# A change to a kernel

A Trainium2 kernel in raw Bass. Each change is traced through the code before it is run; then its result is given, and at the end why.

## The inputs

From the reference program:

~~~python
D_MODEL = 1024
BATCH = 1
SEQ = 256
DEPTH = 2
N_A_LAYERS = DEPTH // 2
N_B_LAYERS = DEPTH - N_A_LAYERS
EPS = 1e-6
NEG_INF = -1e30
GDN_QK_HEADS = 8
GDN_V_HEADS = 16
GDN_HEAD_DIM = 128
GDN_QK_DIM = GDN_QK_HEADS * GDN_HEAD_DIM
GDN_V_DIM = GDN_V_HEADS * GDN_HEAD_DIM
GDN_CONV_DIM = 2 * GDN_QK_DIM + GDN_V_DIM
GDN_IN_DIM = GDN_CONV_DIM + GDN_V_DIM + 2 * GDN_V_HEADS
GDN_CONV_WIDTH = 4
GDN_CHUNK = 64
SWA_Q_HEADS = 16
SWA_KV_HEADS = 4
SWA_GROUP = SWA_Q_HEADS // SWA_KV_HEADS
SWA_HEAD_DIM = 64
SWA_WINDOW = 128
SWA_BLOCK = 128
REL_BUCKETS = 32
REL_MAX_DISTANCE = 128
D_FF = 2816
FFN_CONV_WIDTH = 3
DEPTH_2 = 1
CHUNK = 64
Q_BLOCK = 128
GLA_HEADS = 4
GLA_DK = 128
GLA_DV = 256
GLA_LOWRANK = 16
GLA_GATE_TEMP = 16.0
MLA_HEADS = 8
MLA_Q_LORA = 384
MLA_KV_LORA = 256
MLA_NOPE = 128
MLA_ROPE = 64
MLA_V = 128
ROPE_THETA = 10000.0
D_FF_2 = ((8 * D_MODEL // 3 + 255) // 256) * 256
NORM_EPS = 1e-6
D_IN = sum(IN_SPLITS)
GLA_WIDTH = GLA_HEADS * GLA_DV
def setup_inputs(seed=0):
    out = dict(first_inputs(seed))
    for name, value in second_inputs(seed + 1).items():
        if name != "x":
            out[name + "_2"] = value
    return out
def setup_inputs(seed=0):
    import zlib
    import numpy as np
    out = dict(_drawn_inputs(seed))
    spreads = {}
    factors = {'kv_norm_w': 6.245,
     'b_norm_w': 8.0,
     'b_sinks': 15.092,
     'gla_norm_2': 27.816,
     'q_norm_2': 8.0,
     'kv_norm_2': 8.0,
     'b_gate_2': 8.0,
     'post_mix_norm_2': 3.307,
     'pre_ffn_norm_2': 3.408,
     'post_ffn_norm_2': 49.477,
     'b_a2_2': 3.87}
    for name, (base, spread) in spreads.items():
        noise = np.random.default_rng([zlib.crc32(name.encode()), seed]).standard_normal(out[name].shape)
        drawn = base * np.exp(spread * noise) if base else spread * noise
        out[name] = jnp.asarray(drawn.astype(out[name].dtype))
    for name, factor in factors.items():
        out[name] = (out[name] * factor).astype(out[name].dtype)
    return out
~~~

## The kernel

This version passes the check below. Parts that the changes do not touch are left out, as marked.

~~~python
from contextlib import ExitStack
import numpy as np
import concourse.bass as bass
from concourse import mybir
F32 = mybir.dt.float32
F32R = mybir.dt.float32r
I32 = mybir.dt.int32
ALU = mybir.AluOpType
ACT = mybir.ActivationFunctionType
AX = mybir.AxisListType
P = 128
SEQ, NT = 256, 2
# ... lines 13 to 22 left out
GH, GDV = 4, 256
# ... lines 24 to 30 left out
BASE, _n = {}, 0
for _name, _count in PLAN:
    BASE[_name] = _n
# ... lines 34 to 58 left out
def build(nc, x, stream, cols, tabs, rows, w_a2, rel_table, positions, out, band_scratch):
    with ExitStack() as ctx:
# ... lines 61 to 64 left out
        def sems(stage, names):
            return Named(**{n: sem(f"{stage}_{n}") for n in names.split()})
# ... lines 67 to 83 left out
        area = sb("area", [P, AREA])
# ... lines 85 to 93 left out
        ps = [ctx.enter_context(nc.psum_tensor(f"bank{b}", [P, 512], F32)) for b in range(6)]
# ... lines 95 to 104 left out
        hi_ready, lo_ready, unit_done = sem("hi_ready"), sem("lo_ready"), sem("unit_done")
# ... lines 106 to 110 left out
        def round_unit(act, n):
            act.wait_ge(landed[n.s], 16 * n.q + 16)
            if not n.first:
                act.wait_ge(unit_done, n.u - RING + 1)
# ... lines 115 to 119 left out
        def refill(act, n):
            k = n if isinstance(n, Named) else unit(n)
            if isinstance(k.u, int) and k.u + RING >= UNITS:
                return
            round_unit(act, Named(u=k.u + RING, q=k.q + 1, s=k.s, first=False))
# ... lines 125 to 128 left out
        def weights_still(pe, n, outs, kts, xs, split=None, on_the_way=None):
            pe.wait_ge(lo_ready, n.u + 1)
            i = 0
            for o in outs:
                for k in range(kts):
                    if split:
                        pe.wait_ge(TR.lo, split(k | 1))
# ... lines 136 to 141 left out
            mm.then_inc(unit_done, 1)
        def tokens_still(pe, n, banks, slots, width, ah, al, first, last, halves_first=False, bank_done=None):
            pe.wait_ge(lo_ready, n.u + 1)
            halves = len(banks[0])
            order = [(t, h) for t in range(NT) for h in range(halves)]
            if halves_first:
                order = [(t, h) for h in range(halves) for t in range(NT)]
# ... lines 149 to 157 left out
            mm.then_inc(unit_done, 1)
# ... lines 159 to 177 left out
        root_tmp = sb("root_tmp", [P, 32])
# ... lines 179 to 196 left out
        TR = sems("turn", "turned hi lo")
# ... lines 198 to 214 left out
        def hi_of(act, key, copy, k):
            name, slot = TURNS[key][copy]
            act.wait_ge(TR.turned, TB[key].turned + k // 2 + 1)
            if copy:
                act.wait_ge(TR.lo, split_of(key, copy - 1)(k | 1))
            act.activation(xhi[:, slot + k, :], turn_bank(key, k // 2)[:, k % 2 * SEQ:k % 2 * SEQ + SEQ],
                           ACT.Copy, scale=weight_of(name, k)).then_inc(TR.hi, 1)
        def lo_of(dve, key, copy, k):
            name, slot = TURNS[key][copy]
            dve.wait_ge(TR.hi, split_of(key, copy)(k | 1))
            dve.scalar_tensor_tensor(xlo[:, slot + k, :], turn_bank(key, k // 2)[:, k % 2 * SEQ:k % 2 * SEQ + SEQ],
                                     weight_of(name, k), xhi[:, slot + k, :].bitcast(F32), ALU.mult,
                                     ALU.subtract).then_inc(TR.lo, 1)
        NORMS = {k: i for i, k in enumerate(["a", "ffn0", "b", "ffn1", "final", "mix", "post_mix",
                                             "ffn2", "post_ffn"])}
        squares, rescaled = sem("squares"), sem("rescaled")
# ... lines 231 to 236 left out
        def square(act, key, i, src, junk):
            c = 8 * NORMS[key] + i
            act.activation(junk, src, ACT.Square, accum_out=stat[:, c:c + 1]).then_inc(squares, 1)
        def root_dve(dve, key, pad, done=None, first=None):
            b, n = 8 * NORMS[key], NORMS[key]
            y, w, tmp = root_of(key), pad[:, 0:2], pad[:, 2:4]
            dve.wait_ge(squares, 4 * n + 4)
# ... lines 244 to 282 left out
        def raw_dve(dve, key, last_unit):
            for n, (t, h, cols) in enumerate(BANKS):
                if n < 3:
                    dve.wait_ge(RS.bank, 3 * RAW[key] + n + 1)
                else:
                    for k in range(4):
                        lo_of(dve, key, 0, k)
                    dve.wait_ge(unit_done, last_unit + 1)
# ... lines 291 to 293 left out
        def turn_pair(pe, key, pair):
# ... lines 295 to 299 left out
            mm.then_inc(TR.turned, 1)
        def last_two_still(pe, units, slots, ah, al, order=BANKS, next_key=None):
            for i, (t, h, cols) in enumerate(order):
# ... lines 303 to 306 left out
                for n, slot in zip(units, slots):
                    pe.wait_ge(lo_ready, n.u + 1)
                    mm = three(ACC[t][h], ah[:, slot, tok], al[:, slot, tok], whi[:, n.s, cols], wlo[:, n.s, cols],
                               False, n is units[1])
                    if i == 3:
                        mm.then_inc(unit_done, 1)
                if i < 3:
                    mm.then_inc(RS.bank, 1)
        def two_still(pe, key, units, outs):
# ... lines 316 to 320 left out
            for k in range(KD):
                if k in (2, 3):
                    turn_pair(pe, key, k)
                pe.wait_ge(TR.lo, split_of(key)(k))
                for n, o in zip(units, outs):
# ... lines 326 to 328 left out
                    if k == KD - 1:
                        mm.then_inc(unit_done, 1)
# ... lines 331 to 336 left out
        FS = sems("ffn", "scaled first tap conv silu act hi lo")
# ... lines 338 to 348 left out
        def ffn_pe(pe, f, conv, next_key=None):
# ... lines 350 to 357 left out
            def down(j, i, first=False):
                pe.wait_ge(s.lo, before + j + 4 * i + 1)
# ... lines 360 to 377 left out
            pe.wait_ge(s.lo, before + NF)
            last_two_still(pe, [ffn_unit(f, j, 0, "down") for j in (NF - 2, NF - 1)], [(NF - 2) % 4, (NF - 1) % 4], fhi, flo,
                           BANKS if conv else HALVES, next_key)
        def ffn_act(act, f, conv, beside=None):
            s, before = FS, NF * f
            def tile_of(j, i):
                tile, p = j + 4 * i, j % 2
                for half, (what, dst) in enumerate((("gate", ffn_g), ("val", ffn_v))):
# ... lines 386 to 394 left out
                    elif half == 0:
# ... lines 396 to 401 left out
                if j >= 4:
                    act.wait_ge(unit_done, ffn_unit(f, j - 4, i, "down").u + 1)
                act.activation(fhi[:, j % 4, :], ffn_a[:, p, :], ACT.Copy).then_inc(s.hi, 1)
# ... lines 405 to 423 left out
        def ffn_dve(dve, f, conv):
            s, key, before = FS, FKEY[f], NF * f
            def scaled(j, i, half, what):
                bank = ps[4 + j % 2 * 2 + half][:, 0:SEQ]
                dve.wait_ge(unit_done, ffn_unit(f, j, i, what).u + 1)
                dve.tensor_tensor(bank, bank, rbc[:], ALU.mult).then_inc(s.scaled, 1)
            def tile_of(j, i):
# ... lines 431 to 455 left out
                dve.wait_ge(s.hi, before + tile + 1)
                dve.tensor_tensor(flo[:, j % 4, :], ffn_a[:, p, :], fhi[:, j % 4, :].bitcast(F32),
                                  ALU.subtract).then_inc(s.lo, 1)
# ... lines 459 to 466 left out
        CV = sems("conv", "root bcast root_copied scaled first tap conv silu square turned copied_k")
# ... lines 468 to 470 left out
        MU, _o = carve(_o, 32, P)
        DA, _o = carve(_o, 32, P)
        cy, _o = carve(_o, 2, SEQ)
        csq, _o = carve(_o, P)
# ... lines 475 to 481 left out
        UD = W.rearrange("p a b -> p (a b)").rearrange("p (m c) -> p m c", m=32)
# ... lines 483 to 502 left out
        def gates_copy(act):
            act.wait_ge(unit_done, BASE["ba"] + 1)
# ... lines 505 to 511 left out
        def gates_act(act):
            act.wait_ge(GT.absx, 2)
            act.activation(gate_part(0), gs(BETA), ACT.Exp)
            act_link(act.activation(gs(TMP2), gs(TMP), ACT.Abs))
            act_link(act.activation(gs(TMP2), gs(TMP2), ACT.Exp, scale=-1.0))
# ... lines 517 to 539 left out
        def turn_block(pe, c):
# ... lines 541 to 543 left out
            elif 3 <= c < 11:
                pe.wait_ge(CV.copied_k, c - 2)
            elif 11 <= c < 14:
# ... lines 547 to 549 left out
            mm.then_inc(CV.turned, 1)
# ... lines 551 to 584 left out
        def conv_scaled(dve, b):
            dve.wait_ge(unit_done, (BASE["qk"] + b if b < 16 else BASE["v"] + b - 16) + 1)
# ... lines 587 to 613 left out
        def sum_squares(act, b):
            act.wait_ge(CV.turned, b + 1)
            for t in range(NT):
                if b or t:
                    act.wait_ge(CV.square, 2 * b + t)
                c = SSQ * 32 + t * 16 + b
                act.activation(csq, turn_bank_of(b)[:, t * P:t * P + P], ACT.Square,
                               accum_out=gsc[:, c:c + 1]).then_inc(CV.square, 1)
        def qk_act(act):
            for b in range(16):
# ... lines 624 to 630 left out
                if b >= 3:
                    sum_squares(act, b - 3)
# ... lines 633 to 665 left out
        def qk_dve(dve):
            dve.wait_ge(CV.root_copied, 1)
            conv_scaled(dve, 0)
            for b in range(16):
# ... lines 670 to 684 left out
                    dve.tensor_tensor(gsc[:, DEC * 32:DEC * 32 + 32], ps[7][:, 32:64],
                                      gsc[:, GC * 32:GC * 32 + 32], ALU.subtract)
                    dve.tensor_scalar(gs(NGC), gs(GC), -1.0, None, ALU.mult).then_inc(GT.cum_copied, 1)
                if 0 < b < 15:
# ... lines 689 to 695 stand in the diff
                pe.wait_ge(DN.mat, g - 1)
            else:
                pe.wait_ge(CV.square, 26 + 2 * g)
            for t in range(NT):
# ... lines 700 to 703 left out
        def decay_sums(pe, g):
# ... lines 705 to 707 left out
            elif g:
# ... lines 709 to 719 left out
        def z_pe(pe):
            def z_half(u, t):
# ... lines 722 to 727 left out
                if t:
                    mm.then_inc(unit_done, 1)
# ... lines 730 to 732 left out
            for g in range(8):
# ... lines 734 to 738 left out
                elif g < 7:
                    z_half((g + 1) // 2, (g + 1) % 2)
            for u in range(4, 16):
                if u == 4:
                    pe.wait_ge(CV.square, 32)
                elif u % 4 == 0:
                    pe.wait_ge(DN.z_silu, 2 * (u // 4) - 2)
                for t in range(NT):
                    z_half(u, t)
        def z_act(act):
            act.wait_ge(GT.cum_copied, 1)
            def decays(g):
                act.wait_ge(DN.sums, g + 1)
                for i in range(4):
                    ins = act.activation(DA[:, 4 * g + i, :], ps[6 + g % 2][:, i * P:i * P + P], ACT.Exp,
                                         bias=scalar(NGC, i // 2, 2 * g + i % 2))
                ins.then_inc(DN.decay, 1)
            def diagonals(half, blocks):
                act.wait_ge(DN.m_made, 4 * half + 4)
                ms = slice(16 * half, 16 * half + 16)
# ... lines 759 to 766 stand in the diff
            act.activation(gs(NEGC), gs(EGC), ACT.Copy, scale=-1.0).then_inc(DN.exps, 1)
            refill(act, BASE["z"])
            for g in range(1, 8):
                decays(g)
                if g in (1, 2):
                    sum_squares(act, 13 + g)
                if g in (4, 6):
                    refill(act, BASE["z"] + g // 2 - 1)
# ... lines 775 to 782 stand in the diff
                refill(act, BASE["z"] + u)
                if u == 4:
                    act.wait_ge(DN.w_made, 1)
                    act.activation(TN[0:32, :, 32:64], ones[0:32, 0:32].unsqueeze(1).broadcast_to([32, 32, 32]), ACT.Copy,
# ... lines 787 to 799 stand in the diff
            dve.wait_ge(DN.roots, 1)
            for g in range(8):
                bank = ps[4 + g % 2]
                dve.wait_ge(DN.products, g + 1)
                dve.wait_ge(DN.decay, g + 1)
                for i in range(4):
                    t, m = i // 2, 4 * g + i
                    ins = dve.scalar_tensor_tensor(MU[:, m, :], bank[:, t * 256:t * 256 + P], scalar(TMP, t, 2 * g + i % 2),
                                                   DA[:, m, :], ALU.mult, ALU.mult)
                ins.then_inc(DN.m_made, 1)
                if g == 7:
                    for b in (2, 3):
                        own = slice(32 * b, 32 * b + 32)
                        dve.wait_ge(DN.m_made, 8)
                        dve.tensor_copy(MD[own, 16:32, :], MU[own, 16:32, own]).then_inc(DN.d_made, 1)
# ... lines 815 to 825 left out
                tmp = outer[:, 0:n * j].rearrange("p (a b) -> p a b", a=n)
                dve_link(dve.tensor_tensor(tmp, W[:, j + 1:32, j:j + 1].broadcast_to([P, n, j]),
                                           T[:, j:j + 1, 0:j].broadcast_to([P, n, j]), ALU.mult))
                dve_link(dve.tensor_tensor(T[:, j + 1:32, 0:j], T[:, j + 1:32, 0:j], tmp, ALU.add))
            dve.wait_ge(DN.cleared, 1)
# ... lines 831 to 836 stand in the diff
            return ps[(5, 7)[g % 2]]
        def pair_at(n, lag):
            return (n - lag) // 4 if n >= lag and (n - lag) % 4 == 0 and (n - lag) // 4 < 8 else None
        def tile_at(n):
            return (n // 8, n % 8) if n < 32 else (None, None)
        def delta_pe(pe):
            def v_half(c, half):
                n = unit(BASE["v"] + c)
                if half == 0:
                    if c < 2:
                        pe.wait_ge(DN.z_silu, 6)
                    else:
                        pe.wait_ge(CV.conv, 16 + c - 1)
                    if c >= 8 and c % 2 == 0:
                        pe.wait_ge(DN.rooted, (c - 8) // 2 + 1)
# ... lines 852 to 856 left out
                if half:
                    mm.then_inc(unit_done, 1)
            def wout_half(k, t):
                n, tok = unit(BASE["wout"] + k), slice(t * P, t * P + P)
                pe.wait_ge(lo_ready, n.u + 1)
                pe.wait_ge(DN.lo, k // 2 + 1)
# ... lines 863 to 866 left out
                if t:
                    mm.then_inc(unit_done, 1)
            def v_turn(g):
# ... lines 870 to 872 left out
                else:
                    pe.wait_ge(DN.z_silu, 8)
# ... lines 875 to 878 left out
            def tiles(q, i):
                bank, ms = ps[0], range(8 * q, 8 * q + 8)
                if i == 0:
                    if q:
# ... lines 883 to 896 stand in the diff
                        pe.matmul(bank[64:96, c], p3, MU[96:128, m, 96:128], start=True, stop=True)
                        mm = pe.matmul(bank[0:32, c], p, MU[32:64, m, 32:64], start=True, stop=True)
                if i == 5:
                    pe.wait_ge(DN.tile_copied, 7 * q + 5)
# ... lines 901 to 906 stand in the diff
                                       start=True, stop=True)
                mm.then_inc(DN.tile, 1)
            def first_values(g):
                pe.wait_ge(DN.tile_copied, 7 * (g // 2) + 7)
# ... lines 911 to 913 left out
                else:
                    pe.wait_ge(DN.vn2, g)
                for r in range(2):
                    mm = pe.matmul(ps[4][:, r * P:r * P + P], MU[:, 4 * g + r, :], values_of(g)[:, 0, r, :], start=True, stop=True)
                mm.then_inc(DN.vn1p, 1)
            def state(g):
                pe.wait_ge(DN.vn1, 2 * g + 1)
                if g:
                    pe.wait_ge(DN.qs, g)
                pe.matmul(ps[6][:, 0:SEQ], K1[:, g, :], VN_STATE[:], start=True, stop=True).then_inc(DN.s1p, 1)
            def state_products(g):
                pe.wait_ge(DN.s1, g + 1)
                pe.matmul(ps[6][:, 0:SEQ], QK[:, g, P:SEQ], S1[:], start=True, stop=True)
                pe.matmul(ps[6][:, SEQ:512], QK[:, 8 + g, P:SEQ], S1[:], start=True, stop=True).then_inc(DN.kqs, 1)
                pe.wait_ge(DN.vn1, 2 * g + 2)
                if g >= 2:
                    pe.wait_ge(DN.lo, g - 1)
                for r in range(2):
# ... lines 932 to 937 stand in the diff
                mm.then_inc(DN.vn2p, 1)
            def second_out(g):
                pe.wait_ge(DN.vn2, g + 1)
                for r in range(2):
                    mm = pe.matmul(o_bank(g)[:, SEQ + r * P:SEQ + r * P + P], DA[:, 4 * g + 2 + r, :],
                                   VN_OUT[:, r * P:r * P + P], start=True, stop=True)
                mm.then_inc(DN.o2p, 1)
            def turn(g):
                pe.wait_ge(DN.gated, g + 1)
# ... lines 947 to 949 left out
                mm.then_inc(DN.turned, 1)
            for n in range(46):
                if n < 32:
                    v_half(n // 2, n % 2)
                elif n < 36:
                    if n == 32:
                        pe.wait_ge(CV.conv, 31)
                        pe.wait_ge(DN.tile_copied, 28)
                        pe.wait_ge(DN.rooted, 5)
# ... lines 959 to 966 left out
                for lag, stage in ((12, second_out), (8, first_values), (16, turn), (9, state), (5, v_turn),
                                   (10, state_products), (11, second_values)):
                    g = pair_at(n, lag)
                    if g is not None:
                        stage(g)
                q, i = tile_at(n)
                if i in (0, 2, 5, 7):
                    tiles(q, i)
            pe.wait_ge(DN.lo, 8)
            last_two_still(pe, [unit(BASE["wout"] + k) for k in (14, 15)], [slot_of(14), slot_of(15)], xhi, xlo, next_key="ffn0")
        def delta_act(act):
            def first_values(g):
                act.wait_ge(DN.vn1p, g + 1)
                for i, dst in ((V1D, VN_STATE), (RK2B, VN_OUT)):
# ... lines 981 to 983 left out
                    ins.then_inc(DN.vn1, 1)
            def state(g):
                act.wait_ge(DN.s1p, g + 1)
                if g:
                    act.wait_ge(DN.o, g)
                act.activation(S1[:], ps[6][:, 0:SEQ], ACT.Copy).then_inc(DN.s1, 1)
            def query_states(g):
                act.wait_ge(DN.r2, g + 1)
# ... lines 992 to 994 left out
                ins.then_inc(DN.qs, 1)
            def second_values(g):
                act.wait_ge(DN.vn2p, g + 1)
                for r in range(2):
                    ins = act.activation(VN_OUT[:, r * P:r * P + P], ps[4][:, r * P:r * P + P], ACT.Copy,
                                         scale=scalar(RK2B, 1, 2 * g + r))
                ins.then_inc(DN.vn2, 1)
            def copy_v(g):
                act.wait_ge(DN.v_turned, g + 1)
                if 0 < g < 7:
                    act.wait_ge(DN.r2, g)
                src = ps[3][:].rearrange("p (r t c) -> p r t c", r=2, t=NT)
                for t in range(NT):
                    ins = act.activation(values_of(g)[:, t], src[:, :, t, :], ACT.Copy, scale=key_scalar(NK, t, g))
                ins.then_inc(DN.v_copied, 1)
            def squares_of(g):
                act.wait_ge(DN.o, g + 1)
                for i in range(4):
                    if g or i:
                        act.wait_ge(DN.squares, 4 * g + i)
                    act.activation(csq, o_bank(g)[:, i * P:i * P + P], ACT.Square,
                                   accum_out=scalar(OSS, i // 2, 2 * g + i % 2)).then_inc(DN.squares, 1)
            def split(g):
                act.wait_ge(DN.turned, g + 1)
                if g == 4:
                    act.wait_ge(unit_done, BASE["wout"])
                s = slot_of(2 * g)
                act.activation(xhi[:, s:s + 2, :].rearrange("p a b -> p (a b)"), o_bank(g)[:], ACT.Copy,
                               scale=colv("out_norm")).then_inc(DN.hi, 1)
# ... lines 1024 to 1045 stand in the diff
                if n % 2 == 0 and 2 <= n <= 32:
                    conv_finish(act, 16 + c - 1)
                    refill(act, BASE["v"] + c - 1)
                if n >= 35:
# ... lines 1050 to 1052 left out
        def delta_dve(dve):
            dve.wait_ge(IN.band_out, 16)
            def second_out(g):
                dve.wait_ge(DN.o2p, g + 1)
                dve.wait_ge(DN.qs, g + 1)
                o = o_bank(g)[:, SEQ:512]
                dve.tensor_tensor(o, o, S1[:], ALU.add).then_inc(DN.o, 1)
            def rest_of_values(g):
                dve.wait_ge(DN.kqs, g + 1)
                for r in range(2):
                    ins = dve.scalar_tensor_tensor(VN_STATE[:, r * P:r * P + P], ps[6][:, r * P:r * P + P],
                                                   scalar(NEGC, 1, 2 * g + r), values_of(g)[:, 1, r, :], ALU.mult, ALU.add)
# ... lines 1065 to 1075 stand in the diff
                dve_link(ins)
                dve_link(dve.tensor_scalar(y.bitcast(I32), w.bitcast(I32), -0.5,
                                           float(0x5F3759DF - 0x400000 - 0x40000000), ALU.mult, ALU.add))
                for i in range(3):
                    dve_link(dve.tensor_tensor(tmp, w, y, ALU.mult))
# ... lines 1081 to 1084 left out
                ins.then_inc(DN.rooted, 1)
                dve.wait_ge(DN.rooted, g + 1)
# ... lines 1087 to 1089 left out
            def gate(g):
                if g:
                    dve.wait_ge(DN.turned, g)
# ... lines 1093 to 1097 left out
                ins.then_inc(DN.gated, 1)
            def split(g):
                dve.wait_ge(DN.hi, g + 1)
                s = slot_of(2 * g)
                dve.scalar_tensor_tensor(xlo[:, s:s + 2, :].rearrange("p a b -> p (a b)"), o_bank(g)[:], colv("out_norm"),
                                         xhi[:, s:s + 2, :].rearrange("p a b -> p (a b)").bitcast(F32),
                                         ALU.mult, ALU.subtract).then_inc(DN.lo, 1)
            def tile_copy(q, i):
                dve.wait_ge(DN.tile, 4 * q + (2, 4)[i == 7])
                ms = slice(8 * q, 8 * q + 8)
                def copy(dst, rows, cols, n):
                    src = ps[0][rows, cols].rearrange("p (m c) -> p m c", c=n)
                    dve.tensor_copy(dst, src).then_inc(DN.tile_copied, 1)
                if i == 2:
                    copy(TN[32:64, ms, 0:32], slice(32, 64), slice(256, 512), 32)
                    copy(MU[0:32, ms, 32:64], slice(0, 32), slice(256, 512), 32)
                    copy(MU[64:96, ms, 96:128], slice(64, 96), slice(256, 512), 32)
                else:
                    copy(MU[0:64, ms, 64:128], slice(0, 64), slice(0, 512), 64)
# ... lines 1117 to 1128 stand in the diff
        BW = 2 * P + 2
        bias_, _o = carve(0, AH, BW)
        QT, _o = carve(_o, 8, SEQ)
        KT, _o = carve(_o, 2, SEQ + 1)
# ... lines 1133 to 1138 left out
        PARTS = (slice(0, P), slice(P, 384))
# ... lines 1140 to 1144 left out
        SW = sems("swa", "bias row_final row_b cleared copied copied_v")
        AT = sems("attn", "scores maxed exps turned pt_copied outs normed rows hi lo")
        def swa_load(act, tile):
# ... lines 1148 to 1153 left out
            elif tile == 20:
                act.dma_start(posi, positions.broadcast_to([P, SEQ])).then_inc(IN.pos, 16)
            elif tile == 21:
                act.dma_start(row_final, rows["final"].broadcast_to([P, D])).then_inc(SW.row_final, 16)
                act.dma_start(row_b_a2, rows["b_a2"].broadcast_to([P, 512])).then_inc(SW.row_b, 16)
        def swa_pe(pe):
            two_still(pe, "b", [unit(BASE["kv"] + b) for b in range(2)], [ps[b][:, 0:SEQ] for b in range(2)])
            for t in range(NT):
                if t:
                    pe.wait_ge(RS.copied, RAW["b"] + 1)
                for k in range(KD):
# ... lines 1165 to 1170 left out
                    if t and k % 4 == 3:
                        mm.then_inc(unit_done, 1)
            pe.wait_ge(TR.lo, TB["b"].done)
# ... lines 1174 to 1183 left out
            def weights_turn(b):
# ... lines 1185 to 1190 left out
                mm.then_inc(AT.turned, 1)
            def values(b):
# ... lines 1193 to 1195 left out
                elif b >= 6:
                    pe.wait_ge(AT.maxed, 8)
                elif b >= 2:
                    pe.wait_ge(AT.lo, b - 1)
# ... lines 1200 to 1212 left out
            def wo_half(k, t):
                n, tok = unit(BASE["wo"] + k), slice(t * P, t * P + P)
                pe.wait_ge(lo_ready, n.u + 1)
                pe.wait_ge(AT.lo, k + 1)
# ... lines 1217 to 1219 left out
                if t:
                    mm.then_inc(unit_done, 1)
            for n in range(14):
# ... lines 1223 to 1225 left out
                elif n < 12:
                    if n == 8:
                        pe.wait_ge(SW.copied, 10)
                    elif n == 10:
                        pe.wait_ge(AT.lo, 6)
# ... lines 1231 to 1235 left out
                for lag, stage in ((1, scores), (3, values), (4, rows_turn), (2, weights_turn)):
                    if 0 <= n - lag < 8:
                        stage(n - lag)
            pe.wait_ge(AT.lo, 8)
            last_two_still(pe, [unit(BASE["wo"] + k) for k in (6, 7)], [6, 7], xhi, xlo, next_key="ffn1")
        def swa_act(act):
# ... lines 1242 to 1244 left out
            act.wait_ge(SW.cleared, 1)
            for t in range(NT):
                act.wait_ge(unit_done, BASE["kv"] + 4)
# ... lines 1248 to 1254 left out
            def exps(b):
                act.wait_ge(AT.maxed, b + 1)
                for r in range(2):
                    for t, own in enumerate((slice(0, P + 1), slice(P + 1, 386))):
                        ins = act.activation(SP[b % 2][:, r, own], SP[b % 2][:, r, own], ACT.Exp,
                                             bias=att(0, AH)[:, 2 * b + r, t:t + 1], accum_out=att(1, AH)[:, 2 * b + r, t:t + 1])
                ins.then_inc(AT.exps, 1)
            def pt_copies(b):
                act.wait_ge(AT.turned, b + 1)
# ... lines 1264 to 1268 left out
            def split(b):
                act.wait_ge(AT.rows, b + 1)
                act.activation(xhi[:, b, :], swa_bank(b)[:, SEQ:512], ACT.Copy).then_inc(AT.hi, 1)
            for n in range(12):
                if n < 8:
                    refill(act, BASE["wq"] + n)
                for lag, stage in ((4, split), (1, exps), (2, pt_copies)):
                    if 0 <= n - lag < 8:
                        stage(n - lag)
# ... lines 1278 to 1283 left out
        def swa_clear(dve):
# ... lines 1285 to 1288 left out
            ins.then_inc(SW.cleared, 1)
        def swa_dve(dve):
            dve.wait_ge(RS.copied, RAW["b"] + 1)
            dve.wait_ge(SW.cleared, 1)
            for b in range(2):
                dve.wait_ge(unit_done, BASE["kv"] + b + 1)
                dve.tensor_tensor(KT[:, b, P + 1:], ps[b][:, 0:P], rbc[:, 0:P], ALU.mult)
                dve.tensor_tensor(KT[:, b, 0:P], ps[b][:, P:SEQ], rbc[:, P:SEQ], ALU.mult).then_inc(SW.copied, 1)
            def queries(b):
                dve.wait_ge(unit_done, BASE["wq"] + b + 1)
                dve.scalar_tensor_tensor(QT[:, b, :], ps[b % 2][:, 0:SEQ], AHD ** -0.5, rbc[:], ALU.mult,
                                         ALU.mult).then_inc(SW.copied, 1)
            def maxima(b):
                dve.wait_ge(AT.scores, b + 1)
                if b >= 2:
                    dve.wait_ge(AT.turned, b - 1)
                for r in range(2):
                    for t, own in enumerate((slice(0, P + 1), slice(P + 1, 386))):
                        j = 2 * b + r
                        ins = dve.tensor_tensor_reduce(SP[b % 2][:, r, own], ps[4 + r][:, own],
# ... lines 1309 to 1311 left out
                own = slice(2 * b, 2 * b + 2)
                dve.tensor_scalar(att(0, AH)[:, own, :], att(2, AH)[:, own, :], -1.0, None, ALU.mult).then_inc(AT.maxed, 1)
            def normalise(b):
                own = slice(2 * b, 2 * b + 2)
                dve.wait_ge(AT.exps, b + 1)
                dve_link(dve.reciprocal(att(3, AH)[:, own, :], att(1, AH)[:, own, :]))
# ... lines 1318 to 1320 left out
                for t in range(NT):
                    ins = dve.tensor_tensor(AO[b % 2][:, t, :].rearrange("p (h c) -> p h c", h=2),
                                            swa_bank(b)[:, t * P:t * P + P].rearrange("p (h c) -> p h c", h=2),
                                            att(3, AH)[:, own, t:t + 1].broadcast_to([P, 2, AHD]), ALU.mult)
                ins.then_inc(AT.normed, 1)
            def split(b):
                dve.wait_ge(AT.hi, b + 1)
                dve.tensor_tensor(xlo[:, b, :], swa_bank(b)[:, SEQ:512], xhi[:, b, :].bitcast(F32), ALU.subtract).then_inc(AT.lo, 1)
            dve.wait_ge(SW.bias, 32)
            for n in range(12):
                if n < 8:
                    queries(n)
                for lag, stage in ((1, maxima), (3, normalise), (4, split)):
                    if 0 <= n - lag < 8:
                        stage(n - lag)
# ... lines 1336 to 1339 left out
        MX = sems("mix", "w_a2 row_gate row_post row_ffn copied fed la_made la_x la_ln la suffix decays kdec "
                  "c_squares c_ready c_turned c_hi c_lo gates_in sigmoid kv state o o_squares gated uq_copied up_copied "
# ... lines 1342 to 1368 left out
        LS = [carve(12288 + 384 * i, 384)[0] for i in range(2)]
# ... lines 1370 to 1374 left out
        def block2_pe(pe):
            pe.wait_ge(RS.added, 4 * RAW["mix"] + 3)
            for k in range(4):
                pe.wait_ge(TR.lo, split_of("mix")(2 * k + 1))
# ... lines 1379 to 1397 left out
            def scan_values(t):
# ... lines 1399 to 1403 left out
                else:
                    pe.wait_ge(MX.gated, 1)
# ... lines 1406 to 1412 left out
            def scan_out(t):
                pe.wait_ge(MX.state, 2 * t + 2)
# ... lines 1415 to 1420 left out
            def turn_head(h):
# ... lines 1422 to 1426 left out
                mm.then_inc(TR.turned, 1)
# ... lines 1428 to 1460 left out
            pe.wait_ge(MX.gated, 2)
# ... lines 1462 to 1469 left out
            pe.wait_ge(TR.lo, TB["gla"].done)
# ... lines 1471 to 1488 left out
            def values(h):
                pe.wait_ge(AT.pt_copied, 8 + h + 1)
                if h >= 2:
                    pe.wait_ge(AT.lo, 8 + h - 1)
# ... lines 1493 to 1501 left out
            def weights_turn(h):
# ... lines 1503 to 1507 left out
                mm.then_inc(AT.turned, 1)
            def turn_mixed(half):
                pe.wait_ge(MX.mixed, 2 * half + 2)
                for pair in (2 * half, 2 * half + 1):
# ... lines 1512 to 1515 left out
                    mm.then_inc(TR.turned, 1)
            pe.wait_ge(MX.up_copied, 4)
            for n in range(11):
# ... lines 1519 to 1521 left out
                elif n < 10:
                    pe.wait_ge(MX.ya_used, 4)
                    pe.wait_ge(AT.lo, 8 + n - 7)
                    tokens_still(pe, unit(BASE["omla"] + n - 8), ACC, [n], 512, xhi, xlo, n == 8, False)
                for lag, stage in ((0, scores), (2, values), (3, rows_turn), (1, weights_turn)):
                    if 0 <= n - lag < MH:
                        stage(n - lag)
            for k in range(2, KD):
                pe.wait_ge(AT.lo, 8 + k + 1)
                mm = half_still(pe, unit(BASE["omla"] + k), 0, 8 + k, False, k == KD - 1)
            mm.then_inc(MX.omla_half, 1)
            for k in range(2, KD):
                half_still(pe, unit(BASE["omla"] + k), 1, 8 + k, False, k == KD - 1).then_inc(unit_done, 1)
                if k == 5:
                    turn_mixed(0)
            for k in range(4):
                pe.wait_ge(TR.lo, split_of("mixed")(k))
                half_still(pe, unit(BASE["w2"] + k), 0, k, k == 0)
            turn_mixed(1)
            for k in range(4):
                half_still(pe, unit(BASE["w2"] + k), 1, k, k == 0).then_inc(unit_done, 1)
            for k in range(4, KD):
                pe.wait_ge(TR.lo, split_of("mixed")(k))
# ... lines 1545 to 1548 left out
        def block2_act(act):
            def copy(last, dst, bank, func=ACT.Copy, scale=1.0, done=MX.copied):
                act.wait_ge(unit_done, last + 1)
# ... lines 1552 to 1603 left out
            act.activation(DC, ps[7][:, 0:16], ACT.Exp, scale=1.0 / 16.0).then_inc(MX.decays, 1)
# ... lines 1605 to 1614 left out
            def squares_of(t):
                act.wait_ge(MX.o, t + 1)
                for h in range(GH):
                    own = slice(h * GDV, h * GDV + GDV)
# ... lines 1619 to 1650 left out
            def exps(h):
                act.wait_ge(AT.maxed, 8 + h + 1)
                for t in range(NT):
                    own = LS[h % 2][:, PARTS[t]]
                    ins = act.activation(own, own, ACT.Exp, bias=att(0, MH)[:, h, t:t + 1], accum_out=att(1, MH)[:, h, t:t + 1])
                ins.then_inc(AT.exps, 1)
            def split(h):
                act.wait_ge(AT.rows, 8 + h + 1)
                act.activation(xhi[:, 8 + h, :], ps[6 + h % 2][:, SEQ:512], ACT.Copy).then_inc(AT.hi, 1)
            def pt_copy(h):
                act.wait_ge(AT.turned, 8 + h + 1)
# ... lines 1662 to 1683 left out
            for n, (t, h, cols) in enumerate(BANKS):
                if n < 3:
                    act.wait_ge(RS.bank, 3 * RAW["ffn2"] + n + 1)
                else:
                    act.wait_ge(unit_done, BASE["ffn2"])
# ... lines 1689 to 1693 left out
            for n, (t, h, cols) in enumerate(HALVES):
                if n < 3:
                    act.wait_ge(RS.bank, 3 * RAW["ffn2"] + 4 + n)
                else:
                    act.wait_ge(unit_done, UNITS)
                square(act, "post_ffn", n, ACC[t][h], junk[:, t, cols])
        def block2_dve(dve):
# ... lines 1701 to 1705 left out
            dve.wait_ge(unit_done, BASE["x"] + 1)
            dve.tensor_tensor(XB, ps[4][:, 0:SEQ], rbc[:], ALU.mult).then_inc(MX.fed, 1)
            for h in range(GH):
                dve.wait_ge(unit_done, BASE["gq"] + h + 1)
# ... lines 1710 to 1746 left out
            def gates_in(c):
                dve.wait_ge(unit_done, BASE["gates"] + 4 * c + 4)
# ... lines 1749 to 1753 left out
            def states(t):
# ... lines 1755 to 1757 left out
                for c in (2 * t, 2 * t + 1):
                    if c:
                        dve.wait_ge(MX.state, c)
# ... lines 1761 to 1768 left out
                    ins.then_inc(MX.state, 1)
            def gated(t):
                y, w, tmp = OSQ[:, 8 + t * GH:8 + t * GH + GH], ps[7][:, 0:GH], ps[7][:, GH:2 * GH]
                dve.wait_ge(MX.o_squares, t + 1)
                dve.wait_ge(MX.state, 2 * t + 2)
# ... lines 1774 to 1780 left out
                for h in range(GH):
                    own = slice(h * GDV, h * GDV + GDV)
                    ins = dve.scalar_tensor_tensor(OG[:, t, own], ps[4 + h // 2][:, h % 2 * GDV:h % 2 * GDV + GDV],
                                                   y[:, h:h + 1], GG[:, t, own], ALU.mult, ALU.mult)
                ins.then_inc(MX.gated, 1)
            def rotated(i):
                dve.wait_ge(unit_done, BASE["uq"] + i + 1)
                src = ps[4 + i][:].rearrange("p (a b) -> p a b", a=2)
                own = slice(2 * i, 2 * i + 2)
# ... lines 1790 to 1794 left out
            def queries(i):
                dve.wait_ge(unit_done, BASE["uq"] + i + 1)
# ... lines 1797 to 1818 left out
            def maxima(h):
                dve.wait_ge(AT.scores, 8 + h + 1)
                if h >= 2:
                    dve.wait_ge(AT.turned, 8 + h - 1)
# ... lines 1823 to 1837 left out
            def split(h):
                dve.wait_ge(AT.hi, 8 + h + 1)
                dve.tensor_tensor(xlo[:, 8 + h, :], ps[6 + h % 2][:, SEQ:512], xhi[:, 8 + h, :].bitcast(F32),
                                  ALU.subtract).then_inc(AT.lo, 1)
            for n in range(11):
                if n == 7:
                    dve.wait_ge(MX.sigmoid, 1)
                    for i, (t, h, cols) in enumerate(HALVES):
                        if i < 3:
                            dve.wait_ge(MX.ogla_bank, i + 1)
                        else:
                            dve.wait_ge(unit_done, BASE["ogla"] + KD)
# ... lines 1850 to 1854 left out
            for half in range(2):
                if half == 0:
                    dve.wait_ge(MX.omla_half, 1)
                else:
                    dve.wait_ge(unit_done, BASE["omla"] + KD)
# ... lines 1860 to 1869 left out
            def weighted(key, n, row, order):
                t, h, cols = order[n]
                dve.wait_ge(squares, 4 * NORMS[key] + n + 1)
# ... lines 1873 to 1891 left out
            for t in range(NT):
                r, w, tmp = stat[:, base + 4 + t:base + 5 + t], ps[4][:, t:t + 1], ps[4][:, 2 + t:3 + t]
                weighted("post_ffn", 2 * t, row_ffn, HALVES)
                dve.wait_ge(squares, 4 * NORMS["post_ffn"] + 2 * t + 2)
# ... lines 1896 to 1921 left out
        def start_pe(pe):
# ... lines 1923 to 1926 left out
            for t, landed_x in enumerate((IN.x0, IN.x1)):
                pe.wait_ge(landed_x, 16)
                for pair in range(4):
# ... lines 1930 to 1932 left out
                    if t:
                        mm.then_inc(TR.turned, 1)
        def start_act(act):
# ... lines 1936 to 1956 left out
            act.activation(small[:, 16:32], small[:, 16:32], ACT.Exp).then_inc(GT.rates, 1)
# ... lines 1958 to 1963 left out
        def start_dve(dve):
            dve.memset(band[:], 0.0).then_inc(IN.warm, 1)
            dve.memset(root_tmp[:], 0.0).then_inc(IN.warm, 1)
# ... lines 1967 to 1975 left out
            dve.wait_ge(TR.lo, TB["a"].split + 4)
# ... lines 1977 to 2113 left out
def ffn_units(up_gate, up_val, down):
    g, v, d = still(up_gate), still(up_val), moving(down, 1, D)
    order = [g[0], v[0], g[1], v[1], g[2], v[2], d[0]]
# ... lines 2117 to 2192 left out
~~~

## The check

Each version is built for the chip and then run in the instruction-level simulator with its race detector on. The run must end, and the outputs must be finite and agree with the reference within bounds. A version can fail by a data race, a semaphore race, a deadlock, NaN or inf, wrong values, a read of memory that it has not written, or a refusal by the build. The simulator fills memory that was never written with NaN and refuses most reads of bytes that still belong to an earlier tile. The race detector takes semaphore waits and drains, with what follows from them, as order. Queue order serves between TensorE's matmuls and transposes, except in the row-tile case below; on another engine it does not order a compute instruction's write after an earlier compute instruction's read, whatever the distance. It also counts as data races, when nothing orders them, two engines on one PSUM bank and 32-partition quadrant, reads included; two matmuls from different row tiles of one tiling mode into one bank and quadrant; and two Pool instructions in which different Q7 cores both read or both write the same 16 partitions, the cores being counted from each operand's start partition. A wait on an engine's compute instruction covers its earlier compute instructions. Most reads of SBUF or PSUM bytes last written under another tensor's name are refused, padding included.

## Change 1, to the kernel above

~~~diff
--- before.py
+++ after.py
@@ -689,7 +689,7 @@
                     conv_scaled(dve, b + 1)
             key_roots(dve)
         DN = sems("delta", "roots exps products sums decay m_made mat d_made w_made cleared solved spread rooted z_silu tile tile_copied v_turned v_copied "
-                  "vn1p vn1 s1p s1 kqs qs r2 vn2p vn2 o2p o squares gated turned hi lo")
+                  "unfolded vn1p vn1 s1p s1 kqs qs r2 vn2p vn2 o2p o squares gated turned hi lo")
         def products(pe, g):
             bank = ps[4 + g % 2]
             if g >= 2:
@@ -759,8 +759,9 @@
                 for b in blocks:
                     own = slice(32 * b, 32 * b + 32)
                     act.activation(MD[own, ms, :], MU[own, ms, own], ACT.Copy).then_inc(DN.d_made, 1)
+            sum_squares(act, 13)
+            act.activation(csq[:, 0:1], csq[:, 0:1], ACT.Exp)
             decays(0)
-            sum_squares(act, 13)
             for i, src in ((EGC, GC), (DEC, DEC)):
                 act.activation(gsc[:, i * 32:i * 32 + 32], gsc[:, src * 32:src * 32 + 32], ACT.Exp).then_inc(DN.exps, 1)
             act.wait_ge(DN.exps, 1)
@@ -775,8 +776,8 @@
                 if g == 5:
                     diagonals(0, range(4))
             diagonals(1, range(2))
-            def silu_z(c):
-                for t in range(NT):
+            def silu_z(c, order=(0, 1)):
+                for t in order:
                     act.activation(ZS[:, t, c * 512:c * 512 + 512], z_bank(c, t)[:], ACT.Silu,
                                    scale=root_of("a")[:, t:t + 1]).then_inc(DN.z_silu, 1)
             for u in range(3, 12):
@@ -787,13 +788,14 @@
                                    scale=0.0).then_inc(DN.cleared, 1)
                 if u % 4 == 3:
                     silu_z(u // 4)
-            for u in range(12, 16):
+            for u in (12, 13, 14):
                 refill(act, BASE["z"] + u)
-            silu_z(3)
             act.wait_ge(DN.solved, 1)
             act.activation(TN[32:64, :, 32:64], TN[32:64, :, 0:32], ACT.Copy).then_inc(DN.spread, 1)
+            act.wait_ge(unit_done, BASE["z"] + 16)
+            silu_z(3, (1, 0))
             act.wait_ge(DN.solved, 2)
-            for b in range(4):
+            for b in (1, 3):
                 own = slice(32 * b, 32 * b + 32)
                 act.activation(MU[own, :, own], UD[own], ACT.Copy).then_inc(DN.spread, 1)
         def solve_dve(dve):
@@ -831,6 +833,11 @@
             dve.transpose(TN[:, :, 0:32].rearrange("p m x -> p x m"), T.rearrange("p c x -> p x c")).then_inc(DN.solved, 1)
             dve.transpose(UD.rearrange("p m c -> p c m"), T).then_inc(DN.solved, 1)
             query_roots(dve)
+        def last_spreads(dve):
+            for b in (0, 2):
+                own = slice(32 * b, 32 * b + 32)
+                dve.wait_ge(DN.solved, 2)
+                dve.tensor_copy(MU[own, :, own], UD[own]).then_inc(DN.unfolded, 1)
         def slot_of(k):
             return (k + 8) % 16
         def o_bank(g):
@@ -883,14 +890,15 @@
                         pe.wait_ge(DN.tile_copied, 7 * q)
                     else:
                         pe.wait_ge(DN.solved, 1)
-                        pe.wait_ge(DN.z_silu, 8)
+                        pe.wait_ge(DN.cleared, 1)
+                        pe.wait_ge(DN.z_silu, 7)
                     for j, m in enumerate(ms):
                         c = slice(j * 32, j * 32 + 32)
                         pe.matmul(bank[32:64, c], MU[0:32, m, 32:64], TN[0:32, m, 0:32], start=True, stop=True)
                         mm = pe.matmul(bank[96:128, c], MU[64:96, m, 96:128], TN[64:96, m, 0:32], start=True, stop=True)
                 if i == 2:
                     pe.wait_ge(DN.tile_copied, 7 * q + 2)
-                    pe.wait_ge(DN.spread, 5)
+                    pe.wait_ge(DN.spread, 3)
                     for j, m in enumerate(ms):
                         c, p, p3 = slice(256 + j * 32, 288 + j * 32), PM[32:64, j * 32:j * 32 + 32], PM[96:128, j * 32:j * 32 + 32]
                         pe.matmul(bank[32:64, c], MU[32:64, m, 32:64], p, start=True, stop=True)
@@ -901,6 +909,7 @@
                     for j, m in enumerate(ms):
                         mm = pe.matmul(bank[64:128, j * 64:j * 64 + 64], MU[0:64, m, 64:128], TN[0:64, m, :], start=True, stop=True)
                 if i == 7:
+                    pe.wait_ge(DN.unfolded, 2)
                     pe.wait_ge(DN.tile_copied, 7 * q + 6)
                     for j, m in enumerate(ms):
                         mm = pe.matmul(bank[0:64, j * 64:j * 64 + 64], PM[64:128, j * 64:j * 64 + 64], MU[64:128, m, 64:128],
@@ -932,6 +941,8 @@
                     pe.matmul(o_bank(g)[:, r * P:r * P + P], DA[:, 4 * g + r, :], VN_OUT[:, r * P:r * P + P], start=True, stop=True)
             def second_values(g):
                 pe.wait_ge(DN.r2, g + 1)
+                if g > 5:
+                    pe.wait_ge(DN.rooted, g)
                 for r in range(2):
                     mm = pe.matmul(ps[4][:, r * P:r * P + P], MU[:, 4 * g + 2 + r, :], VN_STATE[:, r * P:r * P + P],
                                    start=True, stop=True)
@@ -1024,22 +1035,27 @@
             def tile_copy(q, i):
                 act.wait_ge(DN.tile, 4 * q + (1, 3)[i == 5])
                 if i == 0:
-                    act.wait_ge(DN.spread, 5)
+                    act.wait_ge(DN.spread, 3)
                     for own in (slice(32, 64), slice(96, 128)):
                         act.activation(PM[own, 0:256], ps[0][own, 0:256], ACT.Copy).then_inc(DN.tile_copied, 1)
                 else:
+                    act.wait_ge(DN.unfolded, 2)
                     act.activation(PM[64:128, :], ps[0][64:128, :], ACT.Copy).then_inc(DN.tile_copied, 1)
             for n in range(46):
                 c = n // 2
+                g = pair_at(n, 11)
+                if g is not None:
+                    second_values(g)
                 if n % 2 and n < 32:
                     conv_first(act, 16 + c)
-                for lag, stage in ((8, first_values), (16, split), (9, state), (10, query_states), (13, squares_of),
-                                   (11, second_values), (6, copy_v)):
+                if n == 1:
+                    refill(act, BASE["z"] + 15)
+                for lag, stage in ((8, first_values), (16, split), (9, state), (10, query_states), (13, squares_of), (6, copy_v)):
                     g = pair_at(n, lag)
+                    if n == 33 and stage is squares_of:
+                        copy_v(7)
                     if g is not None and (g, stage) != (7, copy_v):
                         stage(g)
-                if n == 33:
-                    copy_v(7)
                 q, i = tile_at(n)
                 if i in (0, 5):
                     tile_copy(q, i)
@@ -1065,11 +1081,15 @@
                 ins.then_inc(DN.r2, 1)
             y = gsc[:, SCL * 32:SCL * 32 + 4].rearrange("p (t r) -> p t r", t=NT)
             def root_out(g):
-                pad = ps[1] if g < 5 else root_tmp
+                pad = ps[1] if g < 5 else ps[4][:, SEQ:512]
                 w, tmp = (pad[:, 4 * i:4 * i + 4].rearrange("p (t r) -> p t r", t=NT) for i in range(2))
                 dve.wait_ge(DN.squares, 4 * g + 4)
                 if g < 5:
                     dve.wait_ge(CV.conv, 2 * g + 23)
+                elif g < 7:
+                    dve.wait_ge(DN.vn1, 2 * g + 4)
+                else:
+                    dve.wait_ge(DN.vn2, 8)
                 for t in range(NT):
                     ins = dve.tensor_scalar(w[:, t, :], gs(OSS)[:, t, 2 * g:2 * g + 2], key_scalar(RQ2, t, g), -0.5 * EPS,
                                             ALU.mult, ALU.add)
@@ -1117,12 +1137,16 @@
             for n in range(46):
                 if n % 2 and n < 32:
                     conv_scaled(dve, 16 + n // 2)
+                if n == 1:
+                    last_spreads(dve)
+                q, i = tile_at(n)
+                if i == 7:
+                    tile_copy(q, i)
                 for lag, stage in ((12, second_out), (10, rest_of_values), (14, root_out), (15, gate), (16, split)):
                     g = pair_at(n, lag)
                     if g is not None:
                         stage(g)
-                q, i = tile_at(n)
-                if i in (2, 7):
+                if i == 2:
                     tile_copy(q, i)
                 if n % 2 and n < 32:
                     conv_taps(dve, 16 + n // 2)
~~~

### Trace

1. The diff, in order.
- `DN` gains a semaphore, `unfolded`.
- `z_act`: `sum_squares(act, 13)` moves ahead of `decays(0)`. A new in-place `Exp` on `csq[:, 0:1]` stands between them.
- `silu_z` gets an order argument. The last call becomes `silu_z(3, (1, 0))`, issued after the TN spread and a wait on `unit_done`. `refill(z+15)` is taken out of that loop.
- ACT spreads only diagonal blocks 1 and 3 of MU. `last_spreads` on DVE does 0 and 2 and increments `unfolded`.
- `tiles`: i=0 waits `cleared` 1 and `z_silu` 7; i=2 waits `spread` 3; i=7 also waits `unfolded` 2.
- PE `second_values` waits `rooted` g for g > 5.
- ACT `tile_copy` has new waits. `second_values` goes first in each trip, `refill(z+15)` runs at n=1, and `copy_v(7)` goes before `squares_of(5)`.
- `root_out`: for g ≥ 5 the pad is `ps[4][:, SEQ:512]`, with new waits.
- DVE: `last_spreads` at n=1, and the i=7 copy before the stages.

2. The `csq` change. `sum_squares(13)` runs with b=13. For t=0 it waits `CV.square` 26, writes all of `csq` by `act.activation(csq, ..., ACT.Square, accum_out=...)`, and increments to 27. For t=1 it waits 27, writes `csq` again, and increments to 28. The next line is `act.activation(csq[:, 0:1], csq[:, 0:1], ACT.Exp)`, which reads and writes column 0. Does anything wait for 28 first? No wait stands between the two instructions, and neither `act_link` nor a drain is used. The last satisfied wait is 27, which covers only the t=0 write. The t=1 write and the Exp read therefore sit back to back on ScalarE with no semaphore order.

3. Does queue order serve there? The check grants queue order between TensorE's matmuls and transposes, except in the row-tile case, and not between these two ScalarE instructions. The Trainium skill's VectorE page says a same-engine read after write needs a semaphore, and reports a ScalarE result read stale by the next instruction. The kernel itself waits `CV.square, 2 * b + t` before each rewrite of `csq` in `sum_squares`, and links the `TMP2` chain. The Exp's write of column 0 is likewise unordered after the t=1 write. Its value feeds nothing that is printed, so numbers would not change. The finding is a read-after-write and a write-after-write on the same SBUF bytes, present on every schedule.

4. The next writer of `csq` is `sum_squares(14)` at g=1. Is it ordered after the Exp? `act.wait_ge(DN.exps, 1)` waits on a later ACT instruction, which covers the earlier Exp. That side closes.

5. Spread counts. ACT increments `spread` once for TN, then for b=1 and b=3, a total of 3. Tiles i=2 reads `MU[32:64, m, 32:64]` and block 3, both ACT-written, and the wait on 3 closes it. Tiles i=0 and i=5 read off-diagonal MU blocks and TN. Tiles i=7 reads `MU[64:128, m, 64:128]`, whose block 2 comes from DVE, and `pe.wait_ge(DN.unfolded, 2)` closes it. `first_values` uses block 0 only after `tile_copied`, whose i=7 portion follows PE's `unfolded` wait.

6. Does PM overlay the UD bytes too early? The placement of PM is left out. Even if it does overlay them, the i=0 copy writes rows 32:64 and 96:128, whose UD readers are ACT blocks 1 and 3, behind `spread` 3. The i=5 copy writes rows 64:128 behind `unfolded` 2. Rows 0:32 are not touched.

7. Could the new waits deadlock at n=1? `last_spreads` needs `solved` 2, produced earlier on DVE. `conv_scaled(16)`, ahead of it, needs v unit 0. PE's v_half(0, 1) comes at n=1 before tiles i=2. At n=0, tiles i=0 waits `z_silu` 7, which ACT reaches before `delta_act`. The new wait for `unit_done` at z+16 needs only z_pe's own units, which precede delta_pe. Postponing `refill(z+15)` delays only the unit RING places later. RING is not printed, so that margin is unchecked beyond this.

8. `z_silu` 7 with order (1, 0) covers z_bank(3, 1). Which bank that is stands in left-out lines. The increments remain 8 in all, so `z_silu` 8 in v_turn is still met.

9. Bank 4 in `root_out`. For g=5, at n=34, DVE waits `vn1` 14, which is ACT's first_values(6) finished. PE's first_values(6) had waited `vn2` 6. The next PE write to bank 4 is second_values(6) at n=35, behind `rooted` 6. For g=6, at n=38, the wait is `vn1` 16, and second_values(7) at n=39 waits `rooted` 7. For g=7, at n=42, the wait is `vn2` 8. No bank collision is found inside this loop. DVE writes w and tmp before reading them, and ps[1] already served the same instructions from PSUM, with y in SBUF.

10. Does that chain close on itself? `rooted` 6 needs `squares` 24 from ACT at n=33, which needs `o` 6 from DVE at n=32 and `o2p` 6 from PE at n=32. All lie before PE n=35. rest_of_values(6) at DVE n=34 needs `kqs` 7 from PE n=34. For g=6, `squares` 28 comes at ACT n=37 from PE's second_out(6) at n=36, before n=39. For g=7, `vn2` 8 comes at n=39. There is no cycle.

11. `copy_v(7)` before `squares_of(5)`: at n=33 the ACT list reaches squares_of with g=5, so copy_v(7) runs exactly once. It waits `v_turned` 8, from PE n=33. The buffer of values_of(7) is left out, so its overlap is not judged. ACT's second_values in front needs `vn2p` from the same PE trip, which depends on DVE's earlier `r2`; at n=11 that is rest_of_values(0) from n=10.

12. DVE tile_copy i=7 before the stages needs `tile` 4q+4. PE tiles i=7 needs ACT's i=5 copy from n=8q+5. DVE stages of n=8q+7 are not needed by PE's tiles, though PE second_values in the same trip uses `r2` from an earlier trip. No cycle appears.

13. Weighing: the handshakes in steps 5 to 10 hold as far as they are printed. The certain fault is the Exp on `csq[:, 0:1]` directly behind the unawaited write of `csq`. The left-out bank and buffer placements are lesser doubts. The forecast is a data race reported on `csq` in `z_act`.

Verdict before the run: it fails with a data race (chance of passing: 14 in 100).

### Result

The version failed with a data race.

~~~text
RaceCondition: Single-core race (core 0)
READ(area) without proper synchronization with prior op WRITE(area) which is Activation instruction #111, but this READ is only synchronized with Activation instructions through #110.
Prior Instruction I-498 : ACT Activation wait:S[conv_square]>=27 out=[dt.float32@area_set+16896:[[19900, 128], [1, 128]], dt.float32@gsc_set+413:[[576, 128], [1, 1]]] in=[dt.float32@bank5_set+128:[[512, 128], [1, 128]], 0, 1, 0] func=ActivationFunctionType.Square  update:S[conv_square]++1
Current Instruction I-499 : ACT Activation out=[dt.float32@area_set+16896:[[19900, 128], [1, 1]]] in=[dt.float32@area_set+16896:[[19900, 128], [1, 1]], 0, 1, 0] func=ActivationFunctionType.Exp 
~~~

## Trying a fix

Step 2 found this: I-498 is the `t=1` Square of `sum_squares(act, 13)`, writing `csq` at area+16896 after its wait for 27; I-499 is the added `Exp`, reading column 0 with no wait. A wait for `CV.square` 28 has to separate them.

~~~diff
--- before.py
+++ after.py
@@ -761,4 +761,5 @@
                     act.activation(MD[own, ms, :], MU[own, ms, own], ACT.Copy).then_inc(DN.d_made, 1)
             sum_squares(act, 13)
+            act.wait_ge(CV.square, 28)
             act.activation(csq[:, 0:1], csq[:, 0:1], ACT.Exp)
             decays(0)
~~~

The `t=1` Square itself raises `CV.square` from 27 to 28, so the wait orders both the read and the write of the `Exp` and cannot block on later work. The next `csq` write follows `DN.exps` 1, which covers the `Exp`. The remaining risk is a fault hidden behind this one, in the bank order of `silu_z(3, (1, 0))` or the delayed `refill`, which rest on left-out lines. A pass is more likely than not. Chance of passing: 77 in 100.

The patched version passed the check.

The patched version passed, which confirms the missing wait between the Square and the `Exp`; the faults feared behind left-out lines did not show, and it was not run on a chip. The patch cures the fault. It gives up only the back-to-back issue of those two activations; the early `Exp` and the rest of the change stay. The printed lines show no second place to mend.

## Why change 1 failed

The check's text decides the case: queue order serves between TensorE instructions, except across row tiles, and on ScalarE a read after a write needs a semaphore wait or a drain, or an order that follows from them. Before the change no printed instruction touched `csq` between two Squares, and each Square of `sum_squares` after the first waits `CV.square, 2 * b + t`, the count that the one before it leaves. The added `Exp` entered that chain without such a wait.

On a chip, the Trainium skill's VectorE page reports stale same-engine reads, with a ScalarE accumulator output read as the next `scale` among them, so the Exp could read an old value. Its result has no consumer in the printed lines: `sum_squares(act, 14)` overwrites the column, and the Square's sums leave through `accum_out`. Harm to the output is therefore not expected (not run).

The trace in hindsight. The forecast was right, for the right cause, and step 2 decided it. Step 3's remark that the numbers would not change agrees with the printed lines, but the unordered version was not run to its end to test it. Steps 6, 7, 8 and 11 left PM's place, RING, `z_bank(3, 1)` and `values_of(7)` open, on left-out lines. The patched version keeps all those changes, so the simulator's check accepts them; it settles nothing about the chip. The trace named no second fault.

To carry over. When a dummy activation is added, check that every earlier write of the bytes that it reads or writes, and every earlier read of the bytes that it writes, is ordered before it by a semaphore wait, a drain or what follows from them; ScalarE's queue order does not serve, even for one column of junk.
